# A change to a kernel

A Trainium2 kernel in raw Bass for eight cores. Each change is traced through the code before it is run; then its result is given, and at the end why.

## The inputs

From the reference program:

~~~python
D_MODEL = 2048
BATCH = 8
SEQ = 2048
DEPTH = 1
D_ATT = D_MODEL // 2
ATT_HEAD_DIM = 128
N_ATT_HEADS = D_ATT // ATT_HEAD_DIM
Q_BLOCK = 128
D_SSD = D_MODEL
SSD_HEAD_DIM = 64
N_SSD_HEADS = D_SSD // SSD_HEAD_DIM
SSD_GROUPS = 8
D_STATE = 128
CONV_K = 4
CHUNK = 128
D_XBC = D_SSD + 2 * SSD_GROUPS * D_STATE
D_MIX = D_ATT + D_SSD
PROJ_SIZES = (D_ATT, D_ATT, D_ATT, N_ATT_HEADS, D_ATT, D_SSD, D_XBC, N_SSD_HEADS)
D_PROJ = sum(PROJ_SIZES)
NORM_EPS = 1e-5
kernel_name = "fox_ssd_parallel_heads_deepnorm"
def setup_inputs(seed: int = 0) -> dict:
    key = jax.random.key(seed)
    ks = jax.random.split(key, 12)
    beta = (8.0 * DEPTH) ** -0.25
    x = jax.random.normal(ks[0], (BATCH, SEQ, D_MODEL), jnp.float32)
    w_in = jax.random.normal(ks[1], (DEPTH, D_MODEL, D_PROJ), jnp.float32) * D_MODEL ** -0.5
    b_forget = 2.0 + 0.5 * jax.random.normal(ks[2], (DEPTH, N_ATT_HEADS), jnp.float32)
    conv_w = jax.random.normal(ks[3], (DEPTH, CONV_K, D_XBC), jnp.float32) * CONV_K ** -0.5
    conv_b = 0.02 * jax.random.normal(ks[4], (DEPTH, D_XBC), jnp.float32)
    dt0 = jnp.exp(jax.random.uniform(ks[5], (DEPTH, N_SSD_HEADS), jnp.float32,
                                     math.log(1e-3), math.log(1e-1)))
    dt_bias = dt0 + jnp.log(-jnp.expm1(-dt0))
    a_log = jnp.log(jax.random.uniform(ks[6], (DEPTH, N_SSD_HEADS), jnp.float32, 1.0, 16.0))
    d_skip = 1.0 + 0.1 * jax.random.normal(ks[7], (DEPTH, N_SSD_HEADS), jnp.float32)
    ssd_norm_w = 1.0 + 0.1 * jax.random.normal(ks[8], (DEPTH, D_SSD), jnp.float32)
    w_out = jax.random.normal(ks[9], (DEPTH, D_MIX, D_MODEL), jnp.float32) * (D_MIX ** -0.5) * beta
    ln_g = 1.0 + 0.1 * jax.random.normal(ks[10], (DEPTH, D_MODEL), jnp.float32)
    ln_b = 0.02 * jax.random.normal(ks[11], (DEPTH, D_MODEL), jnp.float32)
    return {"x": x, "w_in": w_in, "b_forget": b_forget, "conv_w": conv_w, "conv_b": conv_b,
            "dt_bias": dt_bias, "a_log": a_log, "d_skip": d_skip, "ssd_norm_w": ssd_norm_w,
            "w_out": w_out, "ln_g": ln_g, "ln_b": ln_b}
~~~

## The kernel

This version passes the check below. Parts that the changes do not touch are left out, as marked.

~~~python
import math
import numpy as np
import concourse.bass as bass
import concourse.mybir as mybir
from concourse.bass_utils import run_bass_kernel_spmd
F32 = mybir.dt.float32
BF16 = mybir.dt.bfloat16
AF = mybir.ActivationFunctionType
ALU = mybir.AluOpType
L = 2048
D = 2048
NCORES = 8
SCALE = 1.0 / math.sqrt(128.0)
ALPHA = 2.0 ** 0.25
# ... lines 15 to 35 left out
    wp = np.zeros((128, tot), np.float32)
# ... lines 37 to 87 left out
    put("lng", np.tile(ln_g[None, :], (128, 1)))
    put("lnb", np.tile(ln_b[None, :], (128, 1)))
    return cp
NSLOT = 10
PROJ = (0, 1, 2)
# ... lines 93 to 99 left out
def unit_order():
    first = [("fdt", 0), ("k", 0), ("xs0", 0), ("q", 0), ("xs1", 0), ("tab", 0), ("k", 1), ("xs0", 1), ("q", 1),
             ("fdt", 1), ("xs1", 1), ("B", 0), ("B", 1), ("C", 0), ("tab", 1), ("C", 1)]
    first += [("tok%d" % tt, q) for q in (0, 1) for tt in range(4)]
    rest = []
    for s in range(2, 32):
        kinds = ["k", "xs0", "q", "xs1", "tok0", "B", "tok1", "C", "tok2", "tok3"]
        if s < 4:
            kinds = ["fdt"] + kinds[:4] + ["tab"] + kinds[4:]
        elif s % 4 == 0:
# ... lines 110 to 115 stand in the diff
    place = units = 0
    for u in UNITS:
        PLACE[u] = place
        place += 2 if u[0] == "tab" else 1
# ... lines 120 to 124 left out
        if u[0] in CONVS:
            VORD[u] = len(VORD)
        if u[0] in ("xs0", "xs1"):
# ... lines 128 to 135 stand in the diff
    return sum(w[1] % 4 < 3 for w in VORD if VORD[w] < v)
def nk(s):
    return 4 * (s % 4) + 4
ABASE = [sum(nk(x) for x in range(s)) for s in range(33)]
# ... lines 140 to 142 left out
PA = {k: n + 1 for n, k in enumerate(PRO_ACT)}
PD = {k: n + 1 for n, k in enumerate(PRO_DVE)}
# ... lines 145 to 147 left out
def states(n):
    return n + 1 - (n + 1) // 16
def offs(n):
    return n + 1 - (n // 16 + 1)
def slot_table():
# ... lines 153 to 155 left out
    before, held = {}, {}
    for n, k in enumerate(queue):
        before[n] = held.get(k)
        held[k] = n
    nth = [sum(q == queue[n] for q in queue[:n + 1]) for n in range(83)]
    return queue, before, nth
QUEUE, BEFORE, NTH = slot_table()
# ... lines 163 to 171 left out
    i, kind = n // 10, KORD[n % 10]
    return UCOUNT[("tok3" if kind[:3] == "tok" else kind, 4 * i + 3)]
# ... lines 174 to 180 stand in the diff
    if kind == "k":
        return (("kT", s + 1),)
    if kind == "q":
        return (("qT", s + 1),)
    if kind in CONVS:
        return (("acc", VORD[place_of] + 1),)
# ... lines 187 to 189 left out
def count_banks():
    for u, place in PLACE.items():
        if u[0] == "tab":
            FREE[place] = (("pro_dve", PD[(u[1], "tk")]),)
            FREE[place + 1] = (("pro_act", PA[(u[1], "cd")]), ("pro_dve", PD[(u[1], "df")]))
# ... lines 195 to 200 left out
GROUPS0 = [(0, 4), (4, 8), (8, 12), (12, 14)] + [(j, j + 1) for j in range(14, 24)]
GROUPS = [(4 * j, 4 * j + 4) for j in range(6)]
STREAM = [(0, 1), "k", (0, 2), (0, 3), "xs0", "q", "xs1", (1, 0), (1, 1), (1, 2), (1, 3), "B", "C",
          "tok0", "tok1", "tok2", "tok3", (2, 0), (2, 1), (2, 2), (2, 3)]
def mm(n):
    return n * 0.000421 + 0.0015
def act(n, scalars=0, total=False):
    return 0.19 + 0.095 * scalars + n * 0.000833 + (0.19 if total else 0.0)
def dve(n, scalars=0, mode=1):
    return (n / mode + 148) / 960.0 + 0.05 * scalars
def pool(n, two=True):
    return (0.6 if n == 1 else 0.2 if two else 0.35) + n * (0.0021 if two else 0.0011)
class Agenda:
# ... lines 214 to 216 left out
    def add(self, eng, rank, length, piece, after=(), move=None):
        assert piece not in self.pieces, piece
        self.pieces[piece] = (eng, rank, length, [p for p in after if p is not None], move)
    def order(self):
        index = {p: n for n, p in enumerate(self.pieces)}
        left, then = {}, {p: [] for p in self.pieces}
        for p, (eng, rank, length, after, move) in self.pieces.items():
# ... lines 224 to 266 left out
        assert sum(len(v) for v in lists.values()) == len(self.pieces), "pieces come before themselves"
# ... lines 268 to 285 left out
def plan():
    g = Agenda()
    add = g.add
# ... lines 289 to 298 left out
    base = t
# ... lines 300 to 325 left out
        place = PLACE[u]
# ... lines 327 to 344 left out
        prior = None
# ... lines 346 to 370 left out
        elif kind in ("k", "q"):
            add("act", r - 40, act(512), (kind, s), [made] + att_end(s - 2))
        elif kind in CONVS:
# ... lines 374 to 411 left out
    for s in range(32):
# ... lines 413 to 418 left out
        for kb in range(nk(s)):
# ... lines 420 to 458 left out
        for cq in range(4):
# ... lines 460 to 489 left out
            first = [("y", n)] + tables(q) + ([("yn", n - 3)] if n >= 3 else [])
            if c:
                add("dve", t + 1, dve(256), ("t1a", n), first)
                first = [("t1a", n)]
# ... lines 494 to 505 left out
    for n in range(10, 80):
# ... lines 507 to 513 left out
        before = [last_unit(BEFORE[n])] if BEFORE[n] is not None else tables(3) + [("row", 3)]
# ... lines 515 to 520 left out
    for kb in range(24):
        if kb < 3:
            add("pool", begun[27] + 10 * kb, 1.0, ("wo", kb), [last_unit(BEFORE[80 + kb])], (1 << 20, 300.0, 0.0))
        elif kb < 14:
            m = kb - 2
            add("pool", begun[28 + m // 4] + m % 4, 1.0, ("wo", kb), [("unit", "tok3", 28 + m // 4, 3)], (1 << 20, 300.0, 0.0))
        else:
            add("sp", base - 60 + kb - 14, 0.5, ("wo", kb), [last_unit(70 + kb - 14), ("wob", kb - 14)], (1 << 19, 300.0, 0.0))
    late = [("st_att", 30), ("st_att", 31), ("st_y", 126), ("st_y", 127)]
    def mix(t):
        before = [("st_att", 28 + t // 4), ("st_y", 112 + t)]
        if t == 0:
# ... lines 533 to 561 stand in the diff
            add("sp", b + 23, 0.5, ("out_", t), [("bias", t)], (1 << 20, 300.0, 0.0))
            if t + 4 < 16:
                x_in(t + 4)
        else:
            add("dve", b + 21, 0.3, ("laststat",), [("res", t, n) for n in range(4)])
# ... lines 567 to 574 stand in the diff
class Gate:
    def __init__(self, e, sems):
        self.e = e
        self.sems = sems
        self.passed = {}
    def wait_ge(self, name, count):
        if count > self.passed.get(name, 0):
            self.passed[name] = count
            self.e.wait_ge(self.sems[name], count)
def build_program():
# ... lines 585 to 587 left out
    coffs, ctot = cp_layout()
# ... lines 589 to 591 left out
    whalf = nc.dram_tensor("whalf", [7, 10, 2, 128, 1024], F32, kind="ExternalInput").ap()
    w_out = nc.dram_tensor("w_out", [24, 2, 128, 1024], F32, kind="ExternalInput").ap()
    cpack = nc.dram_tensor("cpack", [128, ctot], F32, kind="ExternalInput").ap()
    out = nc.dram_tensor("out", [L, D], F32, kind="ExternalOutput").ap()
    mixd = nc.dram_tensor("mixd", [L, 3072], BF16, kind="Internal").ap()
# ... lines 597 to 601 left out
    def place(off, shape, dtype, name):
        cnt[0] += 1
        return nc.alloc_sbuf_tensor_at("%s_%d" % (name, cnt[0]), list(shape), dtype, offset=off)
# ... lines 605 to 612 left out
    xoff = cur[0]
    xq = [alloc([128, 16, 512], BF16, "xq") for _ in range(4)]
    slots = [alloc([128, 2048], BF16, "slab") for _ in range(NSLOT)]
    coff = cur[0]
# ... lines 617 to 624 left out
    loff = cur[0]
    KT = ring(5, [128, 512], BF16, "kT")
    VV = ring(5, [128, 4, 130], BF16, "V")
# ... lines 628 to 638 left out
    ROWB = ring(3, [128, 512], F32, "rowb")
    DEC = ring(2, [128, 512], BF16, "dec")
# ... lines 641 to 645 left out
    car = alloc([128, 256], F32, "carry")
# ... lines 647 to 654 left out
    OA = ring(2, [128, 2, 130], F32, "oa")
    RI = ring(4, [128, 2], F32, "rinv")
    ATT = ring(2, [128, 4, 128], BF16, "att")
# ... lines 658 to 665 left out
    st6 = alloc([128, 2, 24], F32, "st6")
    mv = alloc([128, 2, 4], F32, "mv")
    idb = alloc([128, 128], BF16, "idb")
    poff = cur[0]
# ... lines 670 to 676 left out
    assert lend - poff >= 3 * 4096
    slots += [place(poff + k * 4096, [128, 2048], BF16, "slab") for k in range(3)]
    sf = place(GBC_OFF, [128, 1024], F32, "sf")
    sx = place(ROWB_OFF, [128, 2048], F32, "sx")
# ... lines 681 to 690 stand in the diff
    lnb = place(o + 24576, [128, D], F32, "lnb")
    assert o + 32768 <= lend
    banks = [nc.alloc_psum_tensor("bank%d" % i, [128, 512], F32) for i in range(8)]
# ... lines 694 to 696 left out
    def conv_block(kind, i):
        return (2 * i, 2 * i + 1, 16 + i, 24 + i)[CONVS.index(kind)]
# ... lines 699 to 716 left out
    def wait_tok(g, kinds, s):
        for kind in kinds:
            if on_pe(s):
# ... lines 720 to 725 stand in the diff
    def wait_rows(g, i, q):
        if i < 2:
# ... lines 728 to 730 left out
    def wait_piece(g, q, j):
# ... lines 732 to 734 left out
        else:
            g.wait_ge("d_xq%d_%d" % (q, j), 16)
# ... lines 737 to 761 stand in the diff
        def take_bank(place):
            for name, count in FREE.get(place - 3, ()):
                g.wait_ge(name, count)
            return banks[PROJ[place % 3]]
        for piece in order["pe"]:
            what = piece[0]
            if what == "unit":
                kind, s, j = piece[1:]
                i, q = s // 4, s % 4
                bk = take_bank(PLACE[(kind, s)])
                wait_piece(g, q, j)
                if kind[:3] == "tok":
# ... lines 774 to 777 left out
                    for k in range(4):
                        ins = e.matmul(bk[:, :], xq[q][:, 4 * j + k, tt * 128:(tt + 1) * 128], sv[:, k, :],
                                       start=j == 0 and k == 0, stop=j == 3 and k == 3)
                else:
# ... lines 782 to 790 left out
                    for k in range(4):
                        ins = e.matmul(bk[0:w, :], sv[:, 4 * j + k, :], xq[q][:, 4 * j + k, :],
# ... lines 793 to 839 left out
            elif what == "pv":
# ... lines 841 to 854 left out
                for b in ((0, 1) if j < 2 else (1,)):
                    for jj in (2 * b, 2 * b + 1):
# ... lines 857 to 860 left out
                        ins = e.matmul(banks[PV0 + b][:, (jj % 2) * 130:(jj % 2) * 130 + 129],
# ... lines 862 to 875 left out
            elif what == "ya" or (what == "y" and piece[1] % 16 == 0):
# ... lines 877 to 884 left out
                for h in range(4):
                    ins = e.matmul(banks[YB][:, h * 64:(h + 1) * 64], mt[:, h * 128:(h + 1) * 128],
                                   x_[:, cq, h * 64:(h + 1) * 64], start=h == 0, stop=h == 3 and c == 0)
                if c == 0:
                    ins.then_inc(sems["y"], 1)
            elif what == "y":
                n = piece[1]
                s, i, c, cq = chunk(n)
                ck = slice(cq * 128, (cq + 1) * 128)
                g.wait_ge("prv", states(n - 1))
                e.matmul(banks[YB][:, 256:512], CTr[s % 2][:, ck], PRV[n % 2][:, :], start=False,
                         stop=True).then_inc(sems["y"], 1)
            elif what == "st":
                n = piece[1]
                s, i, c, cq = chunk(n)
                g.wait_ge("xdd", states(n))
                wait_tok(g, ("B",), s)
                g.wait_ge("cbc", n + 1)
                e.matmul(banks[CBK][:, 128:384], BTOK[s % 2][:, cq, :], XDD[n % 2][:, :], start=True,
                         stop=True).then_inc(sems["st"], 1)
# ... lines 905 to 912 stand in the diff
                    ins = e.matmul(bk[:, :], ma[:, j, :] if j < 16 else mb[:, j - 16, :],
# ... lines 914 to 919 stand in the diff
            what = piece[0]
            if what == "start":
                g.wait_ge("d_sf", 16)
# ... lines 923 to 926 left out
                g.wait_ge("d_cst", 16)
                e.activation(out=pr2[:, 1:2], in_=cc("prm", 2, 3), func=AF.Exp).then_inc(sems["cast_act"], 1)
            elif what == "px":
                q = piece[1]
                bk = banks[PROJ[PLACE[("fdt", q)] % 3]]
                g.wait_ge("unit", UCOUNT[("fdt", q)])
                g.wait_ge("setup", 4)
                if q > 0:
                    g.wait_ge("tabT", q)
                e.activation(out=sp_[:, :], in_=bk[0:64, :], func=AF.Identity, bias=pr2[0:64, 0:1],
                             scale=cc("prm", 1, 2, 64)).then_inc(sems["pro_act"], 1)
# ... lines 938 to 945 left out
            elif what == "cd":
                q = piece[1]
                bk = banks[PROJ[(PLACE[("tab", q)] + 1) % 3]]
# ... lines 949 to 1020 left out
            elif what == "tokZ":
                kind, s = piece[1:]
                t = 4 * s + int(kind[3:])
                bk = banks[PROJ[PLACE[(kind, s)] % 3]]
# ... lines 1025 to 1042 left out
            elif what == "dec":
# ... lines 1044 to 1048 left out
                hs = slice(h * 128, (h + 1) * 128)
                ins = e.activation(out=DEC[n % 2][:, hs], in_=ROWB[n % 3][:, hs], func=AF.Exp,
                                   bias=nb[:, c, 4 * i + h:4 * i + h + 1])
                if h == 3:
                    ins.then_inc(sems["dec"], 1)
            elif what == "prv":
                n = piece[1]
                g.wait_ge("car", states(n))
                g.wait_ge("y", n)
                e.copy(out=PRV[(n + 1) % 2][:, :], in_=car[:, :]).then_inc(sems["prv"], 1)
            elif what == "sq":
                n = piece[1]
                g.wait_ge("uu", n + 1)
# ... lines 1062 to 1071 stand in the diff
                e.activation(out=mv[:, 1, 2:3], in_=mv[:, 1, 1:2], func=AF.Sqrt, bias=cc("prm", 4, 5)).then_inc(sems["sqrt"], 1)
    def dve_program(e):
        g = Gate(e, sems)
        for piece in order["dve"]:
            what = piece[0]
            if what == "start":
                for b in range(5):
                    ins = e.memset(VV[b][:, :, 128:130], 2.0)
                g.wait_ge("d_sf", 16)
# ... lines 1081 to 1084 left out
                g.wait_ge("d_cst", 16)
# ... lines 1086 to 1089 left out
                e.tensor_scalar(out=pr2[:, 1:2], in0=pr2[:, 1:2], scalar1=-1.0, scalar2=None, op0=ALU.mult).then_inc(sems["setup"], 1)
                g.wait_ge("setup", 1)
                e.memset(pr2[0:32, 1:2], 1.0).then_inc(sems["setup"], 1)
                g.wait_ge("d_tab", 32)
                e.tensor_copy(out=idb[:, :], in_=idn[:, 0:128]).then_inc(sems["setup"], 2)
# ... lines 1095 to 1112 left out
            elif what == "pscan":
                q = piece[1]
                first = pr2[0:64, 2:3] if q else 0.0
# ... lines 1116 to 1221 left out
                                op=ALU.subtract).then_inc(sems["T"], 1)
# ... lines 1223 to 1242 left out
                                    op=ALU.add).then_inc(sems["oaf"], 1)
                else:
                    g.wait_ge("att", 2 * s - 1 + b)
                    e.tensor_copy(out=oa[:, :, 0:129], in_=pv[:, :, 0:129]).then_inc(sems["oaf"], 1)
# ... lines 1247 to 1251 left out
                e.reciprocal(out=ri[:, :], in_=oa[:, :, 128]).then_inc(sems["rinv"], 1)
# ... lines 1253 to 1263 left out
                    ins.then_inc(sems["att"], 1)
# ... lines 1265 to 1268 left out
                e.tensor_copy(out=CB[n % 2][:, :], in_=banks[CBK][:, 0:128]).then_inc(sems["cbc"], 1)
# ... lines 1270 to 1282 left out
                    e.tensor_copy(out=car[:, :], in_=banks[CBK][:, 128:384]).then_inc(sems["car"], 1)
# ... lines 1284 to 1286 left out
                                    op=ALU.add).then_inc(sems["car"], 1)
# ... lines 1288 to 1295 left out
            elif what == "t1":
                n = piece[1]
                c, t1 = n % 16, T1[n % 3]
                g.wait_ge("y", n + 1)
                g.wait_ge("yn", n - 2)
                if c > 0:
                    g.wait_ge("t1a", offs(n))
                    e.tensor_tensor(out=t1[:, :], in0=banks[YB][:, 0:256], in1=t1[:, :],
                                    op=ALU.add).then_inc(sems["t1"], 1)
                else:
                    e.tensor_copy(out=t1[:, :], in_=banks[YB][:, 0:256]).then_inc(sems["t1"], 1)
            elif what == "rs1":
# ... lines 1308 to 1310 left out
                e.tensor_scalar(out=ss[:, 0:1], in0=ss[:, 0:1], scalar1=1.0 / 256.0, scalar2=4.0 * EPS, op0=ALU.mult,
                                op1=ALU.add).then_inc(sems["rs1"], 1)
            elif what == "yn":
                n = piece[1]
                g.wait_ge("rs2", n + 1)
                g.wait_ge("d_nw", 16 * (n // 16 + 1))
                g.wait_ge("d_st_y%d" % (n % 2), 16 * (n // 2))
                e.scalar_tensor_tensor(out=YN[n % 2][:, :], in0=T1[n % 3][:, :], scalar=SS[n % 4][:, 1:2], in1=nw[:, :],
                                       op0=ALU.mult, op1=ALU.mult).then_inc(sems["yn"], 1)
            elif what == "res":
# ... lines 1321 to 1339 stand in the diff
                    e.tensor_scalar(out=mv[:, k, 1:2], in0=mv[:, k, 1:2], scalar1=EPS, scalar2=None,
                                    op0=ALU.add).then_inc(sems["mean"], 1)
            elif what == "norm":
                t = piece[1]
                r, k = xt[t % 4], t % 2
# ... lines 1345 to 1358 stand in the diff
                    rj = r[:, a:b]
                    e.scalar_tensor_tensor(out=rj, in0=rj, scalar=mv[:, 1, 0:1], in1=lng[:, a:b], op0=ALU.subtract,
                                           op1=ALU.mult).then_inc(sems["last"], 1)
                    g.wait_ge("last", 2 * j + 1)
                    e.scalar_tensor_tensor(out=rj, in0=rj, scalar=mv[:, 1, 2:3], in1=lnb[:, a:b], op0=ALU.mult,
                                           op1=ALU.add).then_inc(sems["last"], 1)
    def pool_program(e):
        g = Gate(e, sems)
        zero = e.to_reg(0.0)
        low = e.to_reg(-1e30)
        def load_x(q, j):
            e.dma_start(out=xq[q][:, 4 * j:4 * j + 4, :],
                        in_=xT[q, j].rearrange("p (a b) -> p a b", b=512)).then_inc(sems["d_xq%d_%d" % (q, j)], 16)
        for piece in order["pool"]:
# ... lines 1373 to 1384 left out
            elif what == "slab":
# ... lines 1386 to 1391 left out
                to, of = halves(slots[QUEUE[n]], whalf[n // 10 - 1, n % 10])
# ... lines 1393 to 1447 left out
            elif what == "cm":
# ... lines 1449 to 1452 left out
                g.wait_ge("prv", states(n - 1))
                e.tensor_tensor(out=v4(car[:, :]), in0=v4(car[:, :]), in1=wide(cd[:, c, 4 * i:4 * i + 4], 64),
                                op=ALU.mult).then_inc(sems["cm"], 1)
            elif what == "t1x":
                n = piece[1]
                g.wait_ge("t1", n + 1)
                g.wait_ge("xd", n + 1)
                e.tensor_tensor(out=T1[n % 3][:, :], in0=T1[n % 3][:, :], in1=xd[:, :], op=ALU.add).then_inc(sems["t1x"], 1)
            elif what == "uu":
# ... lines 1462 to 1464 left out
                e.tensor_tensor(out=T1[n % 3][:, :], in0=T1[n % 3][:, :], in1=GZ[(n // 4) % 2][:, n % 4, :],
                                op=ALU.mult).then_inc(sems["uu"], 1)
            elif what == "rs2":
                n = piece[1]
# ... lines 1469 to 1474 stand in the diff
                g.wait_ge("mean", 2 * t + 2)
                e.tensor_tensor(out=mv[:, k, 2:3], in0=mv[:, k, 1:2], in1=cc("prm", 3, 4), op=ALU.pow).then_inc(sems["rstd"], 1)
# ... lines 1477 to 1493 stand in the diff
                e.dma_start(out=sf[:, :], in_=wpack[:, 0:1024]).then_inc(sems["d_sf"], 16)
                for h in range(2):
                    e.dma_start(out=sx[:, h * 1024:(h + 1) * 1024],
                                in_=xT[0, 0, :, h * 1024:(h + 1) * 1024]).then_inc(sems["d_sx%d" % h], 16)
                e.dma_start(out=cst[:, :], in_=cpack[:, 0:200]).then_inc(sems["d_cst"], 16)
                g.wait_ge("cast_act", 3)
                g.wait_ge("cast_dve", 3)
                e.dma_start(out=idn[:, :], in_=cpack[:, 200:456]).then_inc(sems["d_tab"], 16)
                e.dma_start(out=rst[:, :], in_=cpack[0:64, coffs["rst"][0]:coffs["rst"][0] + 512]).then_inc(sems["d_tab"], 16)
# ... lines 1503 to 1553 left out
                    sems["d_nw"], 16)
            elif what == "st_att":
                s = piece[1]
                i, q = s // 4, s % 4
                g.wait_ge("att", 2 * s + 2)
                e.dma_start(out=mixd[q * 512:(q + 1) * 512, i * 128:(i + 1) * 128].rearrange("(j p) d -> p j d", p=128),
                            in_=ATT[s % 2][:, :, :]).then_inc(sems["d_st_att%d" % (s % 2)], 16)
            elif what == "st_y":
                n = piece[1]
                s, i, c, cq = chunk(n)
                g.wait_ge("yn", n + 1)
                e.dma_start(out=mixd[c * 128:(c + 1) * 128, 1024 + i * 256:1024 + (i + 1) * 256],
                            in_=YN[n % 2][:, :]).then_inc(sems["d_st_y%d" % (n % 2)], 16)
            elif what == "wo":
                kb = piece[1]
                g.wait_ge("unit", block_done(70 + kb - 14))
                g.wait_ge("d_wob%d" % (kb % 2), 16 * ((kb - 14) // 2 + 1))
# ... lines 1571 to 1579 stand in the diff
                    g.wait_ge("d_row3", 32)
                else:
                    g.wait_ge("fin", 128)
# ... lines 1583 to 1590 stand in the diff
                    g.wait_ge("d_out%d" % (t % 2), 16 * ((t - 4) // 2 + 1))
# ... lines 1592 to 1603 stand in the diff
                e.dma_start(out=out[t * 128:(t + 1) * 128, :], in_=xt[t % 4][:, :]).then_inc(sems["d_out%d" % (t % 2)], 16)
# ... lines 1605 to 1615 stand in the diff
        block.vector(dve_program)
        block.gpsimd(pool_program)
        block.sync(sp_program)
    return nc
def kernel(x, w_in, b_forget, conv_w, conv_b, dt_bias, a_log, d_skip, ssd_norm_w, w_out, ln_g, ln_b):
    x = np.asarray(x, np.float32)
    wpack = make_wpack(np.asarray(w_in, np.float32)[0])
    cpack = make_cpack(np.asarray(b_forget, np.float32)[0], np.asarray(conv_w, np.float32)[0],
# ... lines 1624 to 1627 left out
    wo = np.ascontiguousarray(np.asarray(w_out, np.float32)[0].reshape(24, 128, 2, 1024).transpose(0, 2, 1, 3))
# ... lines 1629 to 1634 left out
    for b in range(NCORES):
        xt = np.ascontiguousarray(x[b].T.reshape(4, 4, 128, 4, 512).transpose(3, 0, 2, 1, 4).reshape(4, 4, 128, 2048))
        in_maps.append({"x_tok": np.ascontiguousarray(x[b]), "xT": xt, "wpack": w0, "whalf": wh, "w_out": wo, "cpack": cpack})
    res = run_bass_kernel_spmd(nc, in_maps, core_ids=list(range(NCORES)))
    return np.stack([np.asarray(r["out"], np.float32) for r in res.results], axis=0)
~~~

## The check

Each version is built for the chip and then run in the instruction-level simulator with its race detector on. The run must end, and the outputs must be finite and agree with the reference within bounds. A version can fail by a data race, a semaphore race, a deadlock, NaN or inf, wrong values, a read of memory that it has not written, or a refusal by the build. The simulator fills memory that was never written with NaN and refuses most reads of bytes that still belong to an earlier tile.

## Change 1, to the kernel above

~~~diff
--- before.py
+++ after.py
@@ -110,6 +110,12 @@
             kinds = ["k", "xs0", "q", "xs1", "B", "C", "tok0", "tok1", "tok2", "tok3"]
         rest += [(kind, s) for kind in kinds]
     return first + rest
+PAIRS = (2, 4, 6, 8, 10, 12)
+KW = 3
+def in_pair(t):
+    return PAIRS[0] <= t < PAIRS[-1] + 2
+def alone(t):
+    return t - sum(x < t for x in PAIRS) * 2
 UNITS = unit_order()
 PLACE, UCOUNT, VORD, FORD, XORD = {}, {}, {}, {}, {}
 def count_units():
@@ -128,8 +134,9 @@
             FORD[u] = len(FORD)
     for t in range(16):
         for n in range(4):
-            PLACE[("out", t, n)] = place
-            place += 1
+            if not in_pair(t):
+                PLACE[("out", t, n)] = place
+                place += 1
 count_units()
 KEPT = {u: sum(w[1] % 4 < 3 for w in VORD if VORD[w] <= VORD[u]) for u in VORD}
 def kept_before(v):
@@ -174,7 +181,7 @@
 def free_bank(place_of):
     kind = place_of[0]
     if kind == "out":
-        return (("res", 4 * place_of[1] + place_of[2] + 1),)
+        return (("res", 4 * alone(place_of[1]) + place_of[2] + 1),)
     s = place_of[1]
     if kind == "fdt":
         return (("pro_act", PA[(s, "x")]),)
@@ -533,29 +540,76 @@
             before += [("unit", "tok3", 28, 3)]
         elif t < 3:
             before += [("fin", "C", 31), ("fin", "B", 31)]
+        elif t == 3:
+            before += late
+        elif in_pair(t - 4):
+            before += [("win", t - 4, 1, 7) if t - 4 in PAIRS else ("win", t - 5, 1, 8)]
         else:
-            before += [("out", t - 3, 3) + (GROUPS if t > 3 else GROUPS0)[-1]]
+            before += [("out", t - 4, 3) + (GROUPS if t > 4 else GROUPS0)[-1]]
         add("sp", base - 70 if t == 0 else base + t * TILE - 40, 4.0, ("mix", t), before, (786432, 120.0, 6.0))
     def x_in(t):
         before = [("out_", t - 4)] if t >= 4 else [("unit", "tok3", 31, 3)] if t < 2 else late
         add("sp", base + t * TILE - 5, 0.5, ("x", t), before, (1 << 20, 300.0, 0.0))
-    for t in range(3):
+    def pair(t, b):
+        back = t - 2 if t > PAIRS[0] else None
+        add("dve", b - 12, dve(128 * KW, 0, 2), ("ws", t, 0), [("mix", t), ("mix", t + 1)] + (
+            [("win", back, 1, 7)] if back else late))
+        for k in (1, 2, 3):
+            add("dve", b - 12, dve(128 * KW, 0, 2), ("ws", t, k), [("ws", t, k - 1)])
+        for s in (0, 1):
+            u = (t, 0) if s else (back, 1) if back else None
+            need = {1: [("mix", t)], 2: [("ws", t, 1), ("wt", KW - 1, 2)], 3: [], 4: [("ws", t, 0)],
+                    5: [("ws", t, 2)] + [("wt3", j) for j in range(KW)], 6: [("mix", t + 1)], 7: [("ws", t, 3)], 8: []}
+            ends = {1: ("we", 0), 2: ("wd", 0), 3: ("wd", 2), 4: ("we", 1), 5: ("wd", 1), 6: ("wd", 3), 7: ("wd", 4),
+                    8: ("wd", 5)}
+            many = {1: KW, 2: KW, 3: 24 - KW, 4: KW, 5: KW, 6: 24 - 2 * KW, 7: 24 - KW, 8: 24 - KW}
+            r = b - 30 + 20 * s
+            for k in range(1, 9):
+                before = need[k] + ([("win", t, s, k - 1)] if k > 1 else [("win",) + u + (8,)] if u else [])
+                before += [ends[k][:1] + u + ends[k][1:]] if u else late + [("res", PAIRS[0] - 1, 3)]
+                add("pe", 1e6 + b + 20 * s + k, many[k] * mm(512), ("win", t, s, k), before)
+            old = [("wp",) + u + (5,)] if u else late
+            add("act", r, act(512), ("we", t, s, 0), [("win", t, s, 1)] + old)
+            add("act", r + 4, act(512), ("we", t, s, 1), [("win", t, s, 4), ("we", t, s, 0)])
+            add("dve", r, dve(512), ("wd", t, s, 0), [("win", t, s, 2), ("we", t, s, 0)] + ([("wd",) + u + (5,)] if u else []))
+            add("dve", r + 1, dve(512), ("wd", t, s, 1), [("win", t, s, 5), ("wd", t, s, 0)])
+            for k, (step, added) in enumerate(((3, 0), (6, 5), (7, 2), (8, 3))):
+                add("dve", r + 2 + k, dve(512) + 0.69, ("wd", t, s, 2 + k), [
+                    ("win", t, s, step), ("wp", t, s, added), ("wd", t, s, 1 + k), ("stat", t - 1)])
+            for k, of in enumerate((("we", t, s, 0), ("wd", t, s, 0), ("we", t, s, 1), ("wd", t, s, 1), ("wd", t, s, 1),
+                                    ("we", t, s, 1))):
+                add("pool", r + k, pool(512), ("wp", t, s, k), [of, ("x", t), ("x", t + 1)] + (
+                    [("wp", t, s, k - 1)] if k else [("wp", t, 0, 5)] if s else []))
+    for t in range(4):
         mix(t)
-    for t in range(4):
         x_in(t)
+    for j in range(KW):
+        for k in range(3):
+            add("dve", base - 20 + j, dve(1024, 0, 2), ("wt", j, k), [("wo", j), ("wo", KW + j)] + late + (
+                [("wt", j, k - 1)] if k else [("wt", j - 1, 2)] if j else []))
+        add("pool", base - 20 + j, pool(1024), ("wt3", j), [("wo", j), ("wo", KW + j)] + late)
     add("sp", base + 16, 1.0, ("ln",), late, (2 << 20, 300.0, 0.0))
     for t in range(16):
         b = base + t * TILE
+        if t in PAIRS:
+            pair(t, b)
         for n in range(4):
+            if in_pair(t):
+                break
             prior = READERS.get(PLACE[("out", t, n)] - 3, [])
+            if t >= 14:
+                prior = prior + [("wd", 12, 1, 4)]
             for a, c in (GROUPS if t else GROUPS0):
                 add("pe", 1e6 + b + n * 5.2 + 0.05 * a, (c - a) * mm(512), ("out", t, n, a, c),
                     [("mix", t)] + [("wo", j) for j in range(a, c)] + list(prior))
                 prior = [("out", t, n, a, c)]
             last = prior[0]
-            add("dve", b + n * 5.2, dve(512) + 0.69, ("res", t, n), [last, ("x", t)] + ([("stat", t - 2)] if t >= 2 else []))
+            add("dve", b + n * 5.2, dve(512) + 0.69, ("res", t, n), [last, ("x", t)] + ([("stat", t - 2), ("wd", 12, 1, 5)] if t >= 14 else []))
+        done = [("res", t, n) for n in range(4)]
+        if in_pair(t):
+            done = [("wd", t, 1, 4)] if t in PAIRS else [("wd", t - 1, 1, 5)]
         if t < 15:
-            add("dve", b + 21, 0.45, ("stat", t), [("res", t, n) for n in range(4)] + ([("norm", t - 2)] if t >= 2 else []))
+            add("dve", b + 21, 0.45, ("stat", t), done + ([("norm", t - 2)] if t >= 2 else []))
             add("pool", b + 21, pool(1), ("rstd", t), [("stat", t)])
             add("dve", b + 22, dve(2048, 2, 2) + dve(2048), ("norm", t), [("rstd", t), ("ln",)])
             add("pool", b + 22, pool(2048), ("bias", t), [("norm", t)])
@@ -567,8 +621,8 @@
             add("act", b + 21, 0.3, ("lastsqrt",), [("laststat",)])
             add("dve", b + 22, 5.5, ("last",), [("lastsqrt",)])
             add("sp", b + 23, 1.5, ("last_",), [("last",)])
-        if t + 3 < 16:
-            mix(t + 3)
+        if t + 4 < 16:
+            mix(t + 4)
         if t == 13:
             add("act", b + 22, 1.6, ("table",), [("norm", 13)])
     return g.order()
@@ -681,10 +735,17 @@
     wo = [slots[QUEUE[80 + n]] for n in range(3)]
     wo += [place(xoff + n * 4096, [128, 2048], BF16, "wo") for n in range(1, 12)]
     wo += [slots[QUEUE[70 + n]] for n in range(10)]
+    o = (loff + 31) // 32 * 32
     mT = [(place(oa, [128, 16, 128], BF16, "mTa"), place(ob, [128, 8, 128], BF16, "mTb"))
-          for oa, ob in ((xoff, poff + 3 * 4096), (coff, coff + 4096), (coff + 6144, coff + 6144 + 4096))]
+          for oa, ob in ((xoff, poff + 3 * 4096), (coff, coff + 4096), (coff + 6144, coff + 6144 + 4096),
+                         (o + 32768, o + 32768 + 4096))]
+    WS = [place(o + 38912 + k * 256 * KW, [128, KW, 128], BF16, "ws") for k in range(4)]
+    woff = o + 38912 + 1024 * KW
+    WT = [[place(woff + (4 * j + k) * 2048, [128, 1024], BF16, "wt") for k in range(4)] for j in range(KW)]
+    eoff = woff + KW * 8192
+    WE = [place(eoff + k * 2048, [128, 512], F32, "we") for k in range(4)]
+    assert eoff + 8192 <= poff
     assert poff + 3 * 4096 + 2048 <= nc.sbuf_top and coff + 2 * 6144 <= cend
-    o = (loff + 31) // 32 * 32
     xt = [place(xoff + (12 + 2 * k) * 4096, [128, D], F32, "xt") for k in range(2)]
     xt += [place(o + k * 8192, [128, D], F32, "xt") for k in range(2)]
     lng = place(o + 16384, [128, D], F32, "lng")
@@ -720,6 +781,13 @@
                 g.wait_ge("trc", XORD[(kind, s)] + 1)
             else:
                 g.wait_ge("d_tr_%s%d" % (kind, s % 2), 16 * nth_load(s))
+    def wait_late(g):
+        g.wait_ge("att", 64)
+        g.wait_ge("yn", 128)
+        g.wait_ge("d_st_att0", 256)
+        g.wait_ge("d_st_att1", 256)
+        g.wait_ge("d_st_y0", 1024)
+        g.wait_ge("d_st_y1", 1024)
     def wait_tables(g, q):
         g.wait_ge("pro_act", PA[(q, "et" if q else "ln")])
         g.wait_ge("pro_dve", PD[(q, "eb" if q else "nb")])
@@ -737,25 +805,27 @@
     def wait_block(g, n):
         g.wait_ge("d_slot%d" % QUEUE[n], 16 * NTH[n])
     def wo_landed(kb):
-        if kb >= 3:
-            return "d_wo%d" % kb, 16
-        return "d_slot%d" % QUEUE[80 + kb], 16 * NTH[80 + kb]
+        if kb < 3:
+            return "d_slot%d" % QUEUE[80 + kb], 16 * NTH[80 + kb]
+        if kb < 14:
+            return "d_xq%d_%d" % divmod(kb - 2, 4), 32
+        return "d_wo%d" % kb, 16
     def rows(i):
         return (slice(0, 1), [1, 128, 512]) if i < 2 else (slice(0, 16), [16, 8, 512])
     names = ["unit", "score", "pv", "cb", "y", "st", "trp", "tabT", "tabE", "out",
              "cast_act", "pro_act", "kT", "qT", "u", "acc", "tanh", "tz", "P", "dec", "sq", "prv", "trc", "sqrt",
              "cast_dve", "pro_dve", "fin", "gz", "T", "oam", "oaf", "att", "cbc", "mt", "car", "t1a", "t1",
-             "rs1", "yn", "rinv", "res", "bn", "mean", "norm", "normed", "last", "setup",
+             "rs1", "yn", "rinv", "res", "bn", "mean", "norm", "last", "setup",
              "halo", "hal", "mask", "sel", "xdd", "xd", "cm", "t1x", "uu", "rs2", "rstd", "bias",
-             "d_cst", "d_sf", "d_sx0", "d_sx1", "d_tab", "d_nw", "d_ln"]
+             "d_cst", "d_sf", "d_sx0", "d_sx1", "d_tab", "d_nw"]
     names += ["tap%d" % k for k in range(3)]
     names += ["d_row%d" % q for q in range(4)] + ["d_rows%d" % q for q in range(4)]
     names += ["d_xq%d_%d" % (q, j) for q in range(4) for j in range(4) if (q, j) != (0, 0)]
-    names += ["d_slot%d" % k for k in range(13)] + ["d_wo%d" % k for k in range(3, 24)]
+    names += ["d_slot%d" % k for k in range(13)] + ["d_wo%d" % k for k in range(14, 24)]
     names += ["d_tr_%s%d" % (k, r) for k in ("xs0", "xs1", "B") for r in range(2)]
     names += ["d_rowb%d" % k for k in range(3)]
     names += ["d_%s%d" % (k, r) for k in ("gbc", "st_att", "st_y", "wob", "out") for r in range(2)]
-    names += ["d_mT%d" % k for k in range(3)] + ["d_xt%d" % k for k in range(4)] + ["d_outq%d" % k for k in range(3)]
+    names += ["d_mT%d" % k for k in range(4)] + ["win", "winp", "we", "wp", "ws", "wt", "wt3"] + ["d_xt%d" % k for k in range(4)]
     sems = {n: nc.alloc_semaphore("s_" + n) for n in names}
     def pe_program(e):
         g = Gate(e, sems)
@@ -905,8 +975,10 @@
             elif what == "out":
                 t, n, a, b = piece[1:]
                 bk = take_bank(PLACE[("out", t, n)])
-                ma, mb = mT[t % 3]
-                g.wait_ge("d_mT%d" % (t % 3), 32 * (t // 3 + 1))
+                ma, mb = mT[t % 4]
+                g.wait_ge("d_mT%d" % (t % 4), 32 * (t // 4 + 1))
+                if t >= 14:
+                    g.wait_ge("win", 6 * (2 * len(PAIRS) - 1) + 5)
                 for j in range(a, b):
                     name, count = wo_landed(j)
                     g.wait_ge(name, count)
@@ -914,6 +986,65 @@
                                    wo[j][:, n * 512:(n + 1) * 512], start=j == 0, stop=j == 23)
                 if b == 24:
                     ins.then_inc(sems["out"], 1)
+            elif what == "win":
+                t, s, k = piece[1:]
+                u = 2 * PAIRS.index(t) + s
+                n0, n1 = slice(s * 512, s * 512 + 512), slice(1024 + s * 512, 1536 + s * 512)
+                def landed(t):
+                    g.wait_ge("d_mT%d" % (t % 4), 32 * (t // 4 + 1))
+                    return mT[t % 4]
+                def product(bk, lhs, rhs, stop=True):
+                    for j in range(KW):
+                        ins = e.matmul(bk[:, :], lhs(j), rhs(j), start=j == 0, stop=stop and j == KW - 1)
+                    return ins
+                def others(bk, m, cols, start=False):
+                    for j in range(2 * KW, 24):
+                        ins = e.matmul(bk[:, :], m[0][:, j, :] if j < 16 else m[1][:, j - 16, :], wo[j][:, cols],
+                                       start=start and j == 2 * KW, stop=j == 23)
+                    return ins
+                if u == 0 and k == 1:
+                    g.wait_ge("res", 4 * PAIRS[0])
+                    g.wait_ge("T", 128)
+                    g.wait_ge("oaf", 64)
+                    g.wait_ge("t1", 128)
+                    g.wait_ge("cbc", 128)
+                    g.wait_ge("car", states(127))
+                if k == 1:
+                    g.wait_ge("we", 2 * u - 1)
+                    m = landed(t)
+                    ins = product(banks[4], lambda j: m[0][:, j, :], lambda j: wo[j][:, n0])
+                elif k == 2:
+                    g.wait_ge("win", 6 * (u - 1) + 1)
+                    g.wait_ge("ws", 4 * (u // 2) + 2)
+                    g.wait_ge("wt", 3 * KW)
+                    ins = product(banks[5], lambda j: WS[1][:, j, :], lambda j: WT[j][1][:, n0])
+                elif k == 3:
+                    g.wait_ge("win", 6 * (u - 1) + 3)
+                    m = landed(t)
+                    product(banks[0], lambda j: m[0][:, KW + j, :], lambda j: wo[KW + j][:, n0], stop=False)
+                    ins = others(banks[0], m, n0)
+                elif k == 4:
+                    g.wait_ge("we", 2 * u)
+                    ins = product(banks[7], lambda j: WS[0][:, j, :], lambda j: WT[j][0][:, n0])
+                elif k == 5:
+                    g.wait_ge("win", 6 * (u - 1) + 2)
+                    g.wait_ge("ws", 4 * (u // 2) + 3)
+                    g.wait_ge("wt3", KW)
+                    ins = product(banks[6], lambda j: WS[2][:, j, :], lambda j: WT[j][3][:, n0])
+                elif k == 6:
+                    g.wait_ge("win", 6 * (u - 1) + 4)
+                    ins = others(banks[3], landed(t + 1), n1, start=True)
+                elif k == 7:
+                    g.wait_ge("win", 6 * (u - 1) + 5)
+                    g.wait_ge("ws", 4 * (u // 2) + 4)
+                    product(banks[2], lambda j: WS[3][:, j, :], lambda j: wo[KW + j][:, n1], stop=False)
+                    ins = others(banks[2], landed(t), n1)
+                else:
+                    g.wait_ge("win", 6 * (u - 1) + 6)
+                    m = landed(t + 1)
+                    product(banks[1], lambda j: m[0][:, KW + j, :], lambda j: WT[j][2][:, n0], stop=False)
+                    ins = others(banks[1], m, n0)
+                ins.then_inc(sems["winp"], 1)
     def act_program(e):
         g = Gate(e, sems)
         for piece in order["act"]:
@@ -1062,10 +1193,21 @@
                 g.wait_ge("yn", n - 3)
                 e.activation(out=xd[:, :], in_=T1[n % 3][:, :], func=AF.Square,
                              accum_out=SS[n % 4][:, 0:1]).then_inc(sems["sq"], 1)
+            elif what == "we":
+                t, s, k = piece[1:]
+                u = 2 * PAIRS.index(t) + s
+                g.wait_ge("winp", 8 * u + (1, 4)[k])
+                if u == 0:
+                    wait_late(g)
+                else:
+                    g.wait_ge("win", 6 * (u - 1) + 1)
+                    g.wait_ge("wp", 6 * (u - 1) + 6)
+                e.activation(out=WE[3 * k][:, :], in_=banks[(4, 7)[k]][:, :], func=AF.Copy,
+                             scale=1.0 / ALPHA).then_inc(sems["we"], 1)
             elif what == "table":
                 g.wait_ge("mean", 28)
                 g.wait_ge("rstd", 14)
-                g.wait_ge("norm", 14)
+                g.wait_ge("norm", 27)
                 e.activation(out=mv[:, 1, 3:4], in_=cc("prm", 4, 5), func=AF.Sqrt, bias=cc("prm", 4, 5))
             elif what == "lastsqrt":
                 g.wait_ge("mean", 31)
@@ -1321,19 +1463,68 @@
                 t, n = piece[1:]
                 r, k = xt[t % 4], t % 2
                 ns = slice(n * 512, (n + 1) * 512)
-                g.wait_ge("out", 4 * t + n + 1)
+                g.wait_ge("out", 4 * alone(t) + n + 1)
                 g.wait_ge("d_xt%d" % (t % 4), 16 * (t // 4 + 1))
                 e.scalar_tensor_tensor(out=r[:, ns], in0=r[:, ns], scalar=ALPHA, in1=banks[PROJ[PLACE[("out", t, n)] % 3]][:, :],
                                        op0=ALU.mult, op1=ALU.add).then_inc(sems["res"], 1)
-                g.wait_ge("res", 4 * t + n + 1)
+                g.wait_ge("res", 4 * alone(t) + n + 1)
                 if n == 0:
                     g.wait_ge("mean", 2 * (t - 1))
                 e.bn_stats(out=st6[:, k, n * 6:(n + 1) * 6], in_=r[:, ns]).then_inc(sems["bn"], 1)
+            elif what == "wt":
+                j, k = piece[1:]
+                left, right = slice(0, 1024), slice(1024, 2048)
+                for kb in (j, KW + j):
+                    name, count = wo_landed(kb)
+                    g.wait_ge(name, count)
+                wait_late(g)
+                if k > 0:
+                    g.wait_ge("wt", 3 * j + k)
+                first, second = ((wo[j][:, right], wo[j][:, left]), (wo[KW + j][:, right], WT[j][0][:, :]),
+                                 (wo[KW + j][:, left], WT[j][1][:, :]))[k]
+                e.tensor_tensor(out=WT[j][k][:, :], in0=first, in1=second, op=ALU.subtract).then_inc(sems["wt"], 1)
+            elif what == "ws":
+                t, k = piece[1:]
+                p = PAIRS.index(t)
+                for x in (t, t + 1):
+                    g.wait_ge("d_mT%d" % (x % 4), 32 * (x // 4 + 1))
+                if p == 0:
+                    wait_late(g)
+                else:
+                    g.wait_ge("winp", 8 * (2 * p - 1) + 7)
+                g.wait_ge("ws", 4 * p + (0, 1, 0, 2)[k])
+                up, low = slice(0, KW), slice(KW, 2 * KW)
+                m0, m1 = mT[t % 4][0], mT[(t + 1) % 4][0]
+                first, second = ((m1[:, up, :], m1[:, low, :]), (WS[0][:, :, :], m0[:, up, :]),
+                                 (m0[:, up, :], m1[:, up, :]), (m0[:, low, :], WS[1][:, :, :]))[k]
+                e.tensor_tensor(out=WS[k][:, :, :], in0=first, in1=second,
+                                op=ALU.subtract if k else ALU.add).then_inc(sems["ws"], 1)
+            elif what == "wd":
+                t, s, k = piece[1:]
+                u = 2 * PAIRS.index(t) + s
+                g.wait_ge("winp", 8 * u + (2, 5, 3, 6, 7, 8)[k])
+                if k < 2:
+                    if u > 0:
+                        g.wait_ge("wp", 6 * (u - 1) + 6)
+                    if k == 0:
+                        g.wait_ge("we", 2 * u + 1)
+                    g.wait_ge("win", 6 * u + k)
+                    e.scalar_tensor_tensor(out=WE[k + 1][:, :], in0=banks[5 + k][:, :], scalar=1.0 / ALPHA, in1=WE[k][:, :],
+                                           op0=ALU.mult, op1=ALU.add).then_inc(sems["win"], 1)
+                else:
+                    x, n = ((t, s), (t + 1, s + 2), (t, s + 2), (t + 1, s))[k - 2]
+                    r = xt[x % 4][:, n * 512:(n + 1) * 512]
+                    g.wait_ge("wp", 6 * u + (1, 6, 3, 4)[k - 2])
+                    e.scalar_tensor_tensor(out=r, in0=r, scalar=ALPHA, in1=banks[(0, 3, 2, 1)[k - 2]][:, :], op0=ALU.mult,
+                                           op1=ALU.add).then_inc(sems["win"], 1)
+                    g.wait_ge("win", 6 * u + k + 1)
+                    g.wait_ge("mean", 2 * (x - 1))
+                    e.bn_stats(out=st6[:, x % 2, n * 6:(n + 1) * 6], in_=r).then_inc(sems["bn"], 1)
             elif what in ("stat", "laststat"):
                 t = piece[1] if what == "stat" else 15
                 k = t % 2
-                g.wait_ge("bn", 4 * t + 4)
-                g.wait_ge("norm", t - 1)
+                g.wait_ge("bn", 4 * t + 7 if t in PAIRS else 4 * t + 4)
+                g.wait_ge("norm", 2 * t - 3)
                 e.bn_aggr(out=mv[:, k, 0:2], in_=st6[:, k, :]).then_inc(sems["mean"], 1)
                 if t < 15:
                     g.wait_ge("mean", 2 * t + 1)
@@ -1345,14 +1536,14 @@
                 g.wait_ge("rstd", t + 1)
                 e.tensor_scalar(out=r[:, :], in0=r[:, :], scalar1=mv[:, k, 0:1], scalar2=mv[:, k, 2:3], op0=ALU.subtract,
                                 op1=ALU.mult).then_inc(sems["norm"], 1)
-                g.wait_ge("norm", t + 1)
-                g.wait_ge("d_ln", 32)
-                e.tensor_tensor(out=r[:, :], in0=r[:, :], in1=lng[:, :], op=ALU.mult).then_inc(sems["normed"], 1)
+                g.wait_ge("norm", 2 * t + 1)
+                g.wait_ge("d_nw", 160)
+                e.tensor_tensor(out=r[:, :], in0=r[:, :], in1=lng[:, :], op=ALU.mult).then_inc(sems["norm"], 1)
             elif what == "last":
                 r = xt[3]
                 g.wait_ge("sqrt", 1)
-                g.wait_ge("res", 64)
-                g.wait_ge("d_ln", 32)
+                g.wait_ge("res", 16)
+                g.wait_ge("d_nw", 160)
                 e.reciprocal(out=mv[:, 1, 2:3], in_=mv[:, 1, 2:3]).then_inc(sems["mean"], 1)
                 g.wait_ge("mean", 32)
                 for j, (a, b) in enumerate(((0, 1024), (1024, 1728), (1728, 2048))):
@@ -1469,6 +1660,27 @@
                 ss = SS[n % 4]
                 g.wait_ge("rs1", n + 1)
                 e.tensor_tensor(out=ss[:, 1:2], in0=ss[:, 0:1], in1=cc("prm", 3, 4), op=ALU.pow).then_inc(sems["rs2"], 1)
+            elif what == "wp":
+                t, s, k = piece[1:]
+                u = 2 * PAIRS.index(t) + s
+                x, n = ((t, s), (t, s + 2), (t, s + 2), (t + 1, s), (t + 1, s + 2), (t + 1, s + 2))[k]
+                r = xt[x % 4][:, n * 512:(n + 1) * 512]
+                g.wait_ge("d_xt%d" % (x % 4), 16 * (x // 4 + 1))
+                if k in (0, 2, 5):
+                    g.wait_ge("we", 2 * u + (1 if k == 0 else 2))
+                else:
+                    g.wait_ge("win", 6 * u + (1 if k == 1 else 2))
+                if k in (2, 5):
+                    g.wait_ge("wp", 6 * u + k)
+                e.tensor_tensor(out=r, in0=r, in1=WE[(0, 1, 3, 2, 2, 3)[k]][:, :], op=ALU.add).then_inc(sems["wp"], 1)
+            elif what == "wt3":
+                j = piece[1]
+                for kb in (j, KW + j):
+                    name, count = wo_landed(kb)
+                    g.wait_ge(name, count)
+                wait_late(g)
+                e.tensor_tensor(out=WT[j][3][:, :], in0=wo[KW + j][:, 1024:2048], in1=wo[j][:, 1024:2048],
+                                op=ALU.subtract).then_inc(sems["wt3"], 1)
             elif what == "rstd":
                 t = piece[1]
                 k = t % 2
@@ -1477,17 +1689,10 @@
             elif what == "bias":
                 t = piece[1]
                 r = xt[t % 4]
-                g.wait_ge("normed", t + 1)
+                g.wait_ge("norm", 2 * t + 2)
                 e.tensor_tensor(out=r[:, :], in0=r[:, :], in1=lnb[:, :], op=ALU.add).then_inc(sems["bias"], 1)
     def sp_program(e):
         g = Gate(e, sems)
-        def wait_late():
-            g.wait_ge("att", 64)
-            g.wait_ge("yn", 128)
-            g.wait_ge("d_st_att0", 256)
-            g.wait_ge("d_st_att1", 256)
-            g.wait_ge("d_st_y0", 1024)
-            g.wait_ge("d_st_y1", 1024)
         for piece in order["sp"]:
             what = piece[0]
             if what == "start":
@@ -1571,9 +1776,13 @@
                 e.dma_start(out=wo[kb][:, :], in_=wob[kb - 14]).then_inc(sems[wo_landed(kb)[0]], 16)
             elif what == "mix":
                 t = piece[1]
-                ma, mb = mT[t % 3]
-                if t >= 3:
-                    g.wait_ge("out", 4 * (t - 3) + 4)
+                ma, mb = mT[t % 4]
+                if t >= 4 and in_pair(t - 4):
+                    g.wait_ge("winp", 8 * (2 * ((t - 4 - PAIRS[0]) // 2) + 1) + (7 if t - 4 in PAIRS else 8))
+                elif t >= 4:
+                    g.wait_ge("out", 4 * alone(t - 4) + 4)
+                elif t == 3:
+                    wait_late(g)
                 elif t == 0:
                     g.wait_ge("unit", UCOUNT[("tok3", 28)])
                     wait_tables(g, 3)
@@ -1583,8 +1792,8 @@
                 s, n = 28 + t // 4, 112 + t
                 g.wait_ge("d_st_att%d" % (s % 2), 16 * (s // 2 + 1))
                 g.wait_ge("d_st_y%d" % (n % 2), 16 * (n // 2 + 1))
-                e.dma_start_transpose(out=ma[:, :, :], in_=mixd[t * 128:(t + 1) * 128, 0:2048]).then_inc(sems["d_mT%d" % (t % 3)], 16)
-                e.dma_start_transpose(out=mb[:, :, :], in_=mixd[t * 128:(t + 1) * 128, 2048:3072]).then_inc(sems["d_mT%d" % (t % 3)], 16)
+                e.dma_start_transpose(out=ma[:, :, :], in_=mixd[t * 128:(t + 1) * 128, 0:2048]).then_inc(sems["d_mT%d" % (t % 4)], 16)
+                e.dma_start_transpose(out=mb[:, :, :], in_=mixd[t * 128:(t + 1) * 128, 2048:3072]).then_inc(sems["d_mT%d" % (t % 4)], 16)
             elif what == "x":
                 t = piece[1]
                 if t >= 4:
@@ -1592,12 +1801,12 @@
                 elif t < 2:
                     g.wait_ge("unit", UCOUNT[("tok3", 31)])
                 else:
-                    wait_late()
+                    wait_late(g)
                 e.dma_start(out=xt[t % 4][:, :], in_=x_tok[t * 128:(t + 1) * 128, :]).then_inc(sems["d_xt%d" % (t % 4)], 16)
             elif what == "ln":
-                wait_late()
-                e.dma_start(out=lng[:, :], in_=cpack[:, coffs["lng"][0]:coffs["lng"][0] + D]).then_inc(sems["d_ln"], 16)
-                e.dma_start(out=lnb[:, :], in_=cpack[:, coffs["lnb"][0]:coffs["lnb"][0] + D]).then_inc(sems["d_ln"], 16)
+                wait_late(g)
+                e.dma_start(out=lng[:, :], in_=cpack[:, coffs["lng"][0]:coffs["lng"][0] + D]).then_inc(sems["d_nw"], 16)
+                e.dma_start(out=lnb[:, :], in_=cpack[:, coffs["lnb"][0]:coffs["lnb"][0] + D]).then_inc(sems["d_nw"], 16)
             elif what == "out_":
                 t = piece[1]
                 g.wait_ge("bias", t + 1)
@@ -1605,11 +1814,9 @@
             elif what == "last_":
                 for j, (a, b) in enumerate(((0, 1024), (1024, 1728), (1728, 2048))):
                     g.wait_ge("last", 2 * j + 2)
-                    e.dma_start(out=out[15 * 128:16 * 128, a:b], in_=xt[3][:, a:b]).then_inc(sems["d_outq%d" % j], 16)
+                    e.dma_start(out=out[15 * 128:16 * 128, a:b], in_=xt[3][:, a:b]).then_inc(sems["d_out1"], 16)
         g.wait_ge("d_out0", 128)
-        g.wait_ge("d_out1", 112)
-        for j in range(3):
-            g.wait_ge("d_outq%d" % j, 16)
+        g.wait_ge("d_out1", 112 + 48)
     with nc.Block() as block:
         block.tensor(pe_program)
         block.scalar(act_program)
~~~

### Trace

1. The diff in order.
   - Unit order: `PAIRS` (2 to 12), `KW = 3`, `in_pair`, `alone`. `PLACE` for "out" only for tiles 0, 1, 14, 15, and `free_bank` counts `res` through `alone`.
   - Agenda: `mix` four deep; new pieces `ws`, `win`, `we`, `wd`, `wp`, `wt`, `wt3`; tiles 14 and 15 get extra predecessors.
   - SBUF: fourth `mT`, then `WS`, `WT`, `WE` after `lnb`.
   - Semaphores: wo blocks 3 to 13 signal on `d_xq`; `normed` merges into `norm`, `d_ln` into `d_nw`, `d_outq` into `d_out1`; new names added.
   - PE: `out` gains a `win` wait for t >= 14; `win` uses banks 0 to 7.
   - ACT `we`, DVE `wt`/`ws`/`wd`, Pool `wp`/`wt3`, and SP `mix`, `ln`, `last_` and final waits.

2. Algebra. Is the seven-product scheme right? With A11 = m0 up and B11 = wo[j] left: WS0 = A21+A22, WS1 = WS0-A11, WS2 = A11-A21, WS3 = A12-WS1. WT0 = B12-B11, WT1 = B22-WT0, WT2 = B21-WT1, WT3 = B22-B12. WE0 = P1/ALPHA, WE1 = WE0 + WS1·WT1, WE2 = WE1 + WS2·WT3, WE3 = WS0·WT0 (all scaled). C12 receives WE1, WE3 and bank 2 (WS3·B22 plus the rest). C21 receives WE2 and bank 1 (A22·WT2 plus the rest). C22 receives WE2, WE3 and bank 3. C11 receives WE0 and bank 0. This is Winograd's form with the sign of the last T folded in, and the `wp` and `wd` tables match it. The values hold.

3. Space. mT[3] takes o+32768 to o+38912, WS 3072 bytes, WT 24576, WE 8192, ending at o+74752. `assert eoff + 8192 <= poff` tests that, but the allocations between `loff` and `poff` are mostly left out, so the total cannot be formed. `st6`, `mv` and `idb` sit just below `poff` and the assertion does not exclude them; the printed lines do not decide it.

4. Merged semaphores. For kb = 3, `divmod(1, 4)` gives d_xq0_1, and the block lies at xoff+4096, the same quarter; kb = 13 gives d_xq2_3. One x load of 16 and one block of 16 make 32, the block issued after units that already passed 16. `norm` now rises twice a tile: `stat` waits 2t-3 = 2(t-2)+1, `table` 27 = 2·13+1, `bias` 2t+2; these agree. `d_nw` reaches 128 from eight loads, then 160, with both `ln` loads issued after `yn` 128. `d_out1`: seven tiles give 112, three parts 48, and only the total is awaited at the end.

5. Late buffers. Who clears the old tiles before WS, WT, WE and mT[3] are written? `ws` for p == 0, `wt`, `wt3`, `we` for u == 0 and `mix` 3 all call `wait_late`. The first `wd` writes WE1 after `we` 1, which ACT raised after its own `wait_late`. Closed for what is printed.

6. `mT` reuse. mix(6) waits `winp` 8·1+7 = 15, step 7 of the pair's second half, the last read of tile 2; DVE's reads precede it because step 7 waited `ws` 4. mix(7) waits 16, step 8. mix(4) waits `out` 4 and mix(5) `out` 8, and `alone` gives 0 and 1. Fine.

7. `WE` and `xt`. For u > 0, `we` and the first two `wd` wait `wp` 6(u-1)+6, so every Pool reader is done; `wd` 1 reads WE1 after `win` 6u+1. The residual steps wait `wp` 6u+(1, 6, 3, 4), matching the list of additions. `bn`: within a pair the order is t, t+1, t, t+1 twice, so tile t is complete at 4t+7 and t+1 at 4t+8, as `stat` waits. GpSimd touches only SBUF here.

8. Banks inside the pairs. Readers and `win` counts per u: bank 5 by `wd` 0 (6u+1), bank 6 by `wd` 1 (+2), bank 0 by `wd` 2 (+3), bank 3 by `wd` 3 (+4), bank 2 by `wd` 4 (+5), bank 1 by `wd` 5 (+6). The next u's steps wait exactly these, step 8 with `g.wait_ge("win", 6 * (u - 1) + 6)`. Banks 4 and 7 wait `we` 2u-1 and 2u. On the way in, u = 0 waits `res` 8 for banks 0 to 2, and `T` 128, `oaf` 64, `t1` 128, `cbc` 128 and `car` for the others. Closed.

9. Banks on the way out. Which counts must tile 14 see? The last pair has u = 11, base 66: `wd` 2 gives 69, `wd` 3 gives 70, `wd` 4 gives 71, `wd` 5 gives 72. The new line is `g.wait_ge("win", 6 * (2 * len(PAIRS) - 1) + 5)` = 6·11+5 = 71. That covers banks 0 and 2, but bank 1 is read by `wd` 5, which raises 72. Does another wait cover it? `take_bank` looks at place-3, tile 1's n = 1, 2, 3 for (14, 0), (14, 1), (14, 2), so `res` 6, 7, 8, long passed. The `d_mT2` wait concerns mix(14), gated on pair 10. The agenda dependency is also `("wd", 12, 1, 4)`. `res` of tile 14 follows `wd` 5 on DVE, and `take_bank` first waits on that at (14, 3).

10. Which product takes bank 1? Units: 10 kinds × 32 = 320 places, 4 for `fdt`, 8 for four two-place `tab`, total 332. Tiles 0 and 1 add 8, so (14, 0) has place 340, and 340 % 3 = 1: `PROJ[1]` is bank 1. This is the very first product after the pairs.

11. Timeline. PE finishes step 8 of u = 11 (`winp` 96, bank 1 full) and stops at `win` 71. DVE completes `wd` 4 and raises 71. PE then starts (14, 0), whose first matmul overwrites bank 1 with `start=True`. DVE meanwhile runs `wd` 4's `bn_stats` and then `wd` 5, which reads all 512 columns of bank 1. Nothing orders the two. The Trainium skill's PSUM page says TensorE writing a bank and quadrant while VectorE reads it raises a collision, with no arbitration.

12. Weighing. Algebra, merged counts, `mT`, `WE` and in-pair bank waits close; the space margin stays undecided. The one open fault is the wait of 71 where bank 1 needs 72, met at tile 14's first product and present on every schedule, since the printed waits contain no edge from `wd` 5 to that matmul. The forecast is a data race on bank 1 between PE and DVE, with damaged values for tile 13 behind it.

Verdict before the run: it fails with a data race (chance of passing: 4 in 100).

### Result

The version failed with a data race.

~~~text
PsumBankConflict: PSUM bank conflict (core 0): DVE READ(bank1) and the earlier PE WRITE(bank1) both use PSUM bank 1, partitions 0-31, and nothing orders them: the earlier instruction is PE instruction #8888 and engine DVE is only synchronized with PE instructions through #8876.
Prior Instruction I-11220 :  PE Matmult out=[dt.float32@bank1_set:[[512, 128], [1, 512]]] in=[dt.bfloat16@wo_125_167_set:[[2048, 128], [1, 512]], dt.bfloat16@mTa_132_174_set+1408:[[2048, 128], [1, 128]]] start_tensor_calc=False stop_tensor_calc=False tile_size=(128, 128) tile_position=(0, 0) 
Current Instruction I-21209 : DVE TensorScalarPtr out=[dt.float32@xt_157_199_set+512:[[2048, 128], [1, 512]]] in=[dt.float32@xt_157_199_set+512:[[2048, 128], [1, 512]], 1.189207115002721, dt.float32@bank1_set:[[512, 128], [1, 512]]] op0=AluOpType.mult reverse0=False op1=AluOpType.add reverse1=False apply_transpose=False is_tensor_scalar_addr=False is_scalar_tensor_tensor=True is_tensor_tensor_scan=False negate_second_output=False  update:S[s_win]++1
~~~

## Trying a fix

Steps 9 to 11. PE #8888, `mTa` +1408 with `wo` offset 0, is j = 11 of (14, 0), 12 past #8876, step 8's last matmul. The DVE read with `xt` +512 is `wd` 5, u = 11. PE needs `win` 72; the agenda needs the same edge.

~~~diff
--- before.py
+++ after.py
@@ -599,5 +599,5 @@
             prior = READERS.get(PLACE[("out", t, n)] - 3, [])
             if t >= 14:
-                prior = prior + [("wd", 12, 1, 4)]
+                prior = prior + [("wd", 12, 1, 5)]
             for a, c in (GROUPS if t else GROUPS0):
                 add("pe", 1e6 + b + n * 5.2 + 0.05 * a, (c - a) * mm(512), ("out", t, n, a, c),
@@ -979,5 +979,5 @@
                 g.wait_ge("d_mT%d" % (t % 4), 32 * (t // 4 + 1))
                 if t >= 14:
-                    g.wait_ge("win", 6 * (2 * len(PAIRS) - 1) + 5)
+                    g.wait_ge("win", 6 * (2 * len(PAIRS) - 1) + 6)
                 for j in range(a, b):
                     name, count = wo_landed(j)
~~~

`wd` 5 raises `win` to 72 after its read of bank 1, so tile 14's first matmul now comes after it. The agenda edge places `out` after step 8 on PE, which avoids a deadlock. 72 is the last increment, 6 for each of 12 halves, so the wait can be met. No space or other count changes. The remaining risks are the undecided SBUF overlap and a late fault in tiles 14 and 15 hidden by this one. Chance of passing: 90 in 100.

The patched version passed the check.

The run confirms that `win` 72 orders `wd` 5 before tile 14's first product and that the program ends. No run split the two hunks, and the patched version was not run on a chip. The patch cures the fault and gives up only the overlap that was the race: (14, 0) comes first on PE and needs 72 for bank 1, so 72 adds no order for banks 0 and 2 behind it. No other printed place shows the slip.

## Why change 1 failed

The rule is in the code: the first product after the pairs must wait for the DVE read that empties its bank. Before the change, `take_bank` gave this, because each tile went through the rotation and the reader of place-3 was the last reader of the bank. The pairs read banks outside `PLACE`, so that wait now reaches back to tile 1.

A chip could be harmed: the Trainium skill's PSUM page gives a collision error and wrong read data for a TensorE write against a VectorE read, without arbitration. Not run there.

The trace in hindsight. The forecast was right, by the right cause. Steps 9 and 10 decided it: 71 against 72, and place 340 giving bank 1; both recount correctly.

Part of the space doubt of step 3 is settled: the version was built and ran, so `assert eoff + 8192 <= poff` held. That assertion does not clear `st6`, `mv` and `idb`; for them the evidence is that the patched version changes none of these offsets and passed. Damage to tile 13 (step 12) follows from `wd` 5 writing `xt` for tile 13; the run stopped at the conflict, so the values were not seen.

To carry over. When a kernel leaves a phase that reads PSUM banks in its own order and returns to a rotating bank scheme, compute which bank the first product takes and compare its wait with the count raised by that bank's last reader, rather than with one count for all banks.
